# A change to a kernel

A Trainium2 kernel in raw Bass. Each change is traced through the code before it is run; then its result is given, and at the end why.

## The inputs

From the reference program:

~~~python
D_MODEL = 1024
BATCH = 1
SEQ = 256
DEPTH = 2
N_A_LAYERS = DEPTH // 2
N_B_LAYERS = DEPTH - N_A_LAYERS
LRU_WIDTH = D_MODEL * 3 // 2
LRU_BLOCKS = 16
LRU_BLOCK_W = LRU_WIDTH // LRU_BLOCKS
CONV_WIDTH = 4
LRU_C = 8.0
N_Q_HEADS = 16
N_KV_HEADS = 2
GROUP = N_Q_HEADS // N_KV_HEADS
HEAD_DIM = 64
ATT_WIDTH = N_Q_HEADS * HEAD_DIM
WINDOW = 128
BLOCK = 128
EPS = 1e-6
DEPTH_2 = 1
N_HEADS_MOBA = 8
N_HEADS_SB = 8
D_MOBA = N_HEADS_MOBA * HEAD_DIM
D_SB = N_HEADS_SB * HEAD_DIM
MOBA_BLOCK = 256
MOBA_TOP_K = 3
Q_CHUNK = 128
ROPE_THETA = 500000.0
ROPE_DIM = HEAD_DIM // 4
D_FF = 2816
FFN_RES = 0.5
D_IN = 3 * D_MOBA + 3 * D_SB + 2 * D_MODEL
NEG = -1e30
_drawn_inputs = setup_inputs
def setup_inputs(seed=0):
    out = dict(first_inputs(seed))
    for name, value in second_inputs(seed + 1).items():
        if name != "x":
            out[name + "_2"] = value
    return out
def setup_inputs(seed=0):
    import zlib
    import numpy as np
    out = dict(_drawn_inputs(seed))
    spreads = {}
    factors = {'a_norm_g': 5.197,
     'a_gate_r_b': 8.0,
     'a_gate_i_b': 8.0,
     'kv_norm_g': 8.0,
     'k_norm_g': 8.0,
     'b_norm_g': 8.0,
     'q_norm_g': 8.0,
     'sinks': 41.343,
     'ffn1_norm_2': 21.744,
     'mix_norm_2': 21.824,
     'b_gate_2': 200.0,
     'ffn2_norm_2': 23.864}
    for name, (base, spread) in spreads.items():
        noise = np.random.default_rng([zlib.crc32(name.encode()), seed]).standard_normal(out[name].shape)
        drawn = base * np.exp(spread * noise) if base else spread * noise
        out[name] = __import__('jax').numpy.asarray(drawn.astype(out[name].dtype))
    for name, factor in factors.items():
        out[name] = (out[name] * factor).astype(out[name].dtype)
    return out
~~~

## The kernel

This version passes the check below. Parts that the changes do not touch are left out, as marked.

~~~python
from contextlib import ExitStack
import numpy as np
import concourse.bass as bass
from concourse import mybir
F32 = mybir.dt.float32
F32R = mybir.dt.float32r
I32 = mybir.dt.int32
ACT = mybir.ActivationFunctionType
ALU = mybir.AluOpType
AX = mybir.AxisListType
P = 128
T = 256
TB = T // P
D = 1024
KD = D // P
LRU = 1536
LT = LRU // P
LB = 96
LG = 4
CONV = 4
LRU_C = 8.0
HD = 64
NQ = 16
NH = 8
DFF = 2816
FT = DFF // P
EPS = 1e-6
SCALE = HD ** -0.5
FFN_RES = 0.5
SLOPES = [float(np.float32(2.0 ** (-8.0 * (h + 1) / NQ))) for h in range(NQ)]
SC = T + P
BIG = 1e30
TWO_PI = 2.0 * np.pi
ROUND = 1.5 * 2.0 ** 23
TURN_1 = 6.28125
TURN_2 = float(np.float32(np.round((TWO_PI - TURN_1) * 2.0 ** 19) / 2.0 ** 19))
TURN_PARTS = [TURN_1, TURN_2, TWO_PI - TURN_1 - TURN_2]
# ... lines 38 to 47 stand in the diff
def half_of(chunk):
    return 2 * chunk + 2 * sum(h <= 2 * chunk + 2 * g for g, h in enumerate(H_RI))
CONV_W, CONV_B, BR, BI, LAM = 0, 48, 60, 72, 84
ROWS_A = 96
KV_G, B_G, F1_G, MIX_G, F2_G, FIN_G, B_GATE, K_G, Q_G = 0, 8, 16, 24, 32, 40, 48, 64, 65
ROWS_B = 66
ROT = 8
IDENT, TRI, DIST, CMASK, SBMASK, FREQ = 0, 128, 256, 512, 768, 1152
N_CONST = FREQ + ROT
HEAD_ROOT = {5: (0, 1), 6: (2,), 8: (3,)}
HEAD_TURN = {6: (0, 1), 8: (2,), 9: (3,), 11: (4,)}
LAG = 4
MIX_TURN = {5: 0, 6: 1, 9: 2, 10: 3}
MIX_TWO = ((4, 5), (7, 0), (4, 5))
MOBA_FILL = [1] * 12
STICK_FILL = [1, 2, 2, 1, 1, 2, 1, 1, 2, 1, 0, 2, 0]
def fill(counts, first, r):
    return range(first + sum(counts[:r]), first + sum(counts[:r + 1]))
def swa_bank(s):
    return 0 if s == 2 else 4 if s >= 5 else 4 + s % 2
def turn_bank(n):
    return 3 if n == 3 else 6 + n % 2
def score_bank(n):
    return (0, 1, 5, 7)[n % 4] if n < NQ else (0, 1, 2, 3, 0, 1, 6, 7)[n - NQ]
def stick_bank(n):
    return (0, 1, 2, 3, 0, 1, 6, 7)[n]
POOL_SUMS = []
DVE_SUMS = [1, 2, 3, 4]
MERGED = [(0, 1), (1, 1), (2, 2), (4, 2), (6, 2)]
WARM = (8, 3)
TOKEN_BANKS = [(0, 0), (0, 1), (1, 0), (1, 1)]
def ffn_two(n, j, u):
    return ((3, 1), (2, 0))[j][u] if n == 0 and j < 2 else 2 - 2 * (j % 2) + u
# ... lines 81 to 103 left out
def build(nc, I, out):
    ctx = ExitStack()
    with ctx:
        def sb(name, shape, dt=F32):
            return ctx.enter_context(nc.sbuf_tensor(name, shape, dt))
        def sem(name):
            return ctx.enter_context(nc.semaphore(name))
        stage = sb("stage", [P, 2, 2, HALF])
        w_hi = sb("w_hi", [P, RING, HALF], F32R)
        w_lo = sb("w_lo", [P, RING, HALF], F32R)
        gate_st = sb("gate_st", [P, 2, 2, GATE_COLS])
        xres = sb("xres", [P, KD, T])
        acts = sb("acts", [P, 30, 2, T], F32R)
        a_hi, a_lo = acts[:, :, 0, :], acts[:, :, 1, :]
# ... lines 118 to 122 left out
        par_a = sb("par_a", [P, ROWS_A])
        par_b = sb("par_b", [P, ROWS_B])
        con = sb("con", [P, N_CONST])
        ones = sb("ones", [P, P])
        eps = sb("eps", [P, 1])
        pos = sb("pos", [P, TB], I32)
        angle = sb("angle", [P, 3, TB * ROT])
        sink = sb("sink", [P, NQ])
        cosine = sb("cosine", [P, TB, 2 * ROT])
        sine = sb("sine", [P, TB, 2 * ROT])
        half_pi = sb("half_pi", [P, 1])
        q_gain = sb("q_gain", [P, 1])
        lam = sb("lam", [P, 8, LT])
        n_ms = sb("n_ms", [P, TB])
        n_std = sb("n_std", [P, TB])
        n_rstd = sb("n_rstd", [P, TB])
        spread = sb("spread", [P, T])
        fin_gain = sb("fin_gain", [P, D])
        fin_ms, fin_ba = sb("fin_ms", [P, 4]), sb("fin_ba", [P, TB])
        head_sq = sb("head_sq", [P, 5 * 8])
        head_std = sb("head_std", [P, 5 * 8])
        head_inv = sb("head_inv", [P, 5 * 8])
        top = sb("top", [P, 2 * (NQ + NH)])
        ntop = sb("ntop", [P, 2 * (NQ + NH)])
        rsum = sb("rsum", [P, 2 * (NQ + NH)])
        rden = sb("rden", [P, 2 * (NQ + NH)])
        two = [ctx.enter_context(nc.psum_tensor(f"bank{2 * b}", [P, 2, 512], F32)) for b in range(4)]
        bank = [two[b // 2][:, b % 2, :] for b in range(8)]
        def tiles(t, n=1):
            return arena[:, t:t + n, :].rearrange("p t n -> p (t n)")
        flat = arena[:, :, :].rearrange("p t n -> p (t n)")
        SQ, XNF = 24, 32
# ... lines 155 to 161 stand in the diff
        rows_n_in, rows_a_in, rows_b_in = sem("rows_n_in"), sem("rows_a_in"), sem("rows_b_in")
# ... lines 163 to 168 stand in the diff
        std_ready, rstd_ready, rb_ready, rb_sb = sem("std_ready"), sem("rstd_ready"), sem("rb_ready"), sem("rb_sb")
        xn_ready, xh_ready, xl_ready = sem("xn_ready"), sem("xh_ready"), sem("xl_ready")
        xh_second = sem("xh_second")
        par_t, par_ready, lam_e, lam_step, lam_ready = (
            sem(n) for n in ("par_t", "par_ready", "lam_e", "lam_step", "lam_ready"))
        conv_b, conv_s, conv_x, xbh, xbl = sem("conv_b"), sem("conv_s"), sem("conv_x"), sem("xbh"), sem("xbl")
        ri_sig = sem("ri_sig")
        lru_a, lru_t, lru_aa, lru_m, lru_s, lru_bx, lru_b, lru_h, lru_silu = (
            sem(n) for n in ("lru_a", "lru_t", "lru_aa", "lru_m", "lru_s", "lru_bx", "lru_b", "lru_h", "lru_silu"))
        gate_raw, y_f, y_hi, y_lo = sem("gate_raw"), sem("y_f"), sem("y_hi"), sem("y_lo")
        qg_ready, sink_col = sem("qg_ready"), sem("sink_col")
        hn_inv = sem("hn_inv")
        v_raw, tok_raw = sem("v_raw"), sem("tok_raw")
        sq_add, sq_sum, sq_half = sem("sq_add"), sem("sq_sum"), sem("sq_half")
        q_raw, hn_sq, hn_sum, hn_std, hn_tok, hn_turn, hn_done = (
            sem(n) for n in ("q_raw", "hn_sq", "hn_sum", "hn_std", "hn_tok", "hn_turn", "hn_done"))
        bias_ready, s_done, s_max, s_neg, p_exp, den_inv, p_norm, p_last, t_done, t_out, o_done, o_out = (
            sem(n) for n in ("bias_ready", "s_done", "s_max", "s_neg", "p_exp", "den_inv", "p_norm", "p_last",
                             "t_done", "t_out", "o_done", "o_out"))
        ff_g, ff_u, m_val = sem("ff_g"), sem("ff_u"), sem("m_val")
        ff_low, ff_add, down_low = sem("ff_low"), sem("ff_add"), sem("down_low")
        silu_b, gate_up, yb_f, yb_hi, yb_lo = (sem(n) for n in ("silu_b", "gate_up", "yb_f", "yb_hi", "yb_lo"))
        ff_silu, ff_f, ff_hi, ff_lo = sem("ff_silu"), sem("ff_f"), sem("ff_hi"), sem("ff_lo")
        trig_s, trig_r, trig_abs, trig_ready = sem("trig_s"), sem("trig_r"), sem("trig_abs"), sem("trig_ready")
        m_raw, rope_a, rope_done = sem("m_raw"), sem("rope_a"), sem("rope_done")
        rope_turn, rope_out = sem("rope_turn"), sem("rope_out")
        z_done, z_sb, sb_abs, sb_exp, sb_ln, sp_done, c_done, d_done, w_exp = (
            sem(n) for n in ("z_done", "z_sb", "sb_abs", "sb_exp", "sb_ln", "sp_done", "c_done", "d_done", "w_exp"))
        sp_hi, sp_lo, tri_in = sem("sp_hi"), sem("sp_lo"), sem("tri_in")
        ym_hi, ym_lo, g_sig = sem("ym_hi"), sem("ym_lo"), sem("g_sig")
        br_done, mg_a, mg_b, mg_f, mg_hi, mg_lo = (
            sem(n) for n in ("br_done", "mg_a", "mg_b", "mg_f", "mg_hi", "mg_lo"))
        fin_acc, fin_sq, fin_g, fin_bias, fin_std, fin_inv = (
            sem(n) for n in ("fin_acc", "fin_sq", "fin_g", "fin_bias", "fin_std", "fin_inv"))
        fin_gain_in, fin_a, fin_d, out_done = sem("fin_gain_in"), sem("fin_a"), sem("fin_d"), sem("out_done")
        def source(n):
            for g, h in enumerate(H_RI):
                if n in (h, h + 1):
                    return (gate_st, gate_hi)[g // 2][:, g % 2, n - h, :], gate_in[g // 2], 16 * 2 * len(GATE_PIECES)
# ... lines 208 to 213 left out
        def score_buf(n):
            at = 24 * T + n % (LAG + 1) * (SC + 2)
            return flat[:, at:at + SC + 2]
# ... lines 217 to 219 left out
        def prob_t(n):
            after = 24 * T + (LAG + 1) * (SC + 2)
            six = (after, after + SC, 59 * T, 59 * T + SC, 38 * T, 45 * T)
            at = six[n % 6]
            return flat[:, at:at + SC]
# ... lines 225 to 230 left out
        def stick_two(n):
            two_parts = acts[:, 16 + 2 * (n % 2):18 + 2 * (n % 2), :, :].rearrange("p k s t -> p (k s t)")
            return two_parts[:, 0:SC], two_parts[:, SC:2 * SC]
        tri, all_ones = acts[:, 24, 0, 0:P], acts[:, 24, 0, P:T]
# ... lines 235 to 249 left out
        def _(sp):
            xt = I["x"].rearrange("o (b p) d -> p (o b) d", p=P)
            for tb in range(TB):
                sp.dma_start(x_tok[:, tb, :], xt[:, tb, :]).then_inc(x_in[tb], 16)
            def load(chunk, src, first=None):
                n = src.shape[1] // 2
                for h in range(2):
                    if first is not None:
                        sp.wait_ge(w_done, first + h)
                    sp.dma_start(stage[:, chunk % 2, h, :].rearrange("p (b n) -> p b n", b=n),
# ... lines 260 to 265 left out
                return half_of(chunk) + 1
            def stream(chunk, n, view):
                j = 0
                while j < n and chunk + j < C_G + 2:
                    load(chunk + j, view(j), split(chunk + j - 2) if chunk + j >= 2 else None)
                    j += 1
                turns = (n - j) // 2
                if turns > 1:
                    base = split(chunk + j - 2)
                    with sp.Fori(0, turns) as i:
                        for b in range(2):
                            load(chunk + j + b, view(i * 2 + (j + b)), base + 2 * b + i * 4)
                    j += 2 * turns
                for r in range(j, n):
                    load(chunk + r, view(r), split(chunk + r - 2))
            def pairs(chunk, wa, wb):
                base = split(chunk - 2)
                with sp.Fori(0, DFF // T) as i:
                    load(chunk, col(wa, i), base + i * 4)
                    load(chunk + 1, col(wb, i), base + 2 + i * 4)
            def col_pairs(chunk, n, w):
                base = split(chunk - 2)
                with sp.Fori(0, n) as i:
                    for b in range(2):
                        load(chunk + b, w.rearrange("(k p) n -> p k n", p=P)[:, 4 * b:4 * b + 4, bass.ds(i * (2 * T), 2 * T)],
                             base + 2 * b + i * 4)
            w_in, w_out = I["a_w_in"][0], I["a_w_out"][0]
            load(C_X, col(w_in, 0))
            for first, name, n in ((CONV_B, "a_conv_b", LT), (BR, "a_gate_r_b", LT), (BI, "a_gate_i_b", LT),
                                   (LAM, "a_lambda", LT)):
                sp.dma_start(rows_a[first:first + n, :], I[name].rearrange("o (k p) -> (o k) p", p=P))\
                    .then_inc(rows_a_in, 16)
# ... lines 298 to 305 stand in the diff
            stream(C_Q, 8, lambda j: col(I["b_w_in"][0], j))
            stream(C_BO, 4, lambda j: row(I["b_w_out"][0], j))
            pairs(C_F1, I["ffn1_w_gate_2"][0], I["ffn1_w_up_2"][0])
            stream(C_D1, 11, lambda j: row(I["ffn1_w_down_2"][0], j))
            col_pairs(C_MIX, 3, I["w_in_2"][0])
            stream(C_MIX + 6, 14, lambda j: col(I["w_in_2"][0], j + 6))
            stream(C_BR, 2, lambda j: row(I["w_branch_moba_2"][0], j))
            stream(C_BR + 2, 2, lambda j: row(I["w_branch_sb_2"][0], j))
            stream(C_WO, 4, lambda j: row(I["w_out_2"][0], j))
            pairs(C_F2, I["ffn2_w_gate_2"][0], I["ffn2_w_up_2"][0])
            stream(C_D2, 11, lambda j: row(I["ffn2_w_down_2"][0], j))
            o = out.rearrange("o (b p) (h n) -> (o b) h p n", p=P, h=2)
            for q in range(4):
                sp.wait_ge((fin_a, fin_d)[q % 2], q // 2 + 1)
                sp.dma_start(o[q // 2, q % 2], tiles(8 + 2 * q, 2)).then_inc(out_done, 16)
            sp.wait_ge(out_done, 64)
        @block.gpsimd
        def _(pool):
            pool.memset(ones[:, :], 1.0).then_inc(set_done, 1)
# ... lines 325 to 331 stand in the diff
                    blocks = I[name][0].rearrange("(g b) i j -> b i g j", b=4)
                    for b, r, n, p, c in GATE_PIECES:
                        pool.dma_start(place[p:p + n, :, w, c:c + LB], blocks[b, r:r + n, 2 * pair:2 * pair + 2, :])\
                            .then_inc(gate_in[pair], 16)
            for first, name, n in ((F1_G, "ffn1_norm_2", KD), (MIX_G, "mix_norm_2", KD), (F2_G, "ffn2_norm_2", KD),
                                   (B_GATE, "b_gate_2", 2 * KD), (B_G, "b_norm_g", KD)):
                pool.dma_start(rows_b[first:first + n, :], I[name].rearrange("o (k p) -> (o k) p", p=P))\
                    .then_inc(rows_b_in, 16)
            for first, name in ((KV_G, "kv_norm_g"), (FIN_G, "final_norm_2")):
                pool.dma_start(rows_b[first:first + KD, :], I[name].rearrange("(k p) -> k p", p=P))\
                    .then_inc(rows_b_in, 16)
            for h in range(2):
                pool.dma_start(rows_b[K_G:K_G + 1, h * HD:(h + 1) * HD], I["k_norm_g"].rearrange("(o d) -> o d", o=1))\
                    .then_inc(rows_b_in, 16)
                pool.dma_start(rows_b[Q_G:Q_G + 1, h * HD:(h + 1) * HD], I["q_norm_g"]).then_inc(rows_b_in, 16)
            pool.dma_start(con[:, P:N_CONST], I["constants"][:, P:N_CONST]).then_inc(con_in, 16)
# ... lines 348 to 354 stand in the diff
                    .then_inc(lru_bx, 1)
            for g in range(LG):
                pool.wait_ge(lru_a, g + 1)
                pool.wait_ge(lru_bx, g + 1)
                pool.tensor_tensor(tiles(XB + 3 * g, 3), tiles(AA + 3 * g, 3), tiles(AA + 3 * g, 3), ALU.mult)\
                    .then_inc(lru_aa, 1)
            def square_sums(n):
                def plus(a, b, w):
                    pool.tensor_tensor(tiles(SQ + a, w), tiles(SQ + a, w), tiles(SQ + b, w), ALU.add).then_inc(sq_add, 1)
                pool.wait_ge(xl_ready, KD * (n + 2))
                pool.wait_ge(sq_ready, 4 * n)
                done = 3 * POOL_SUMS.index(n)
                plus(0, 2, 2)
                plus(4, 6, 2)
                pool.wait_ge(sq_add, done + 2)
                plus(0, 4, 2)
                pool.wait_ge(sq_add, done + 3)
                pool.tensor_tensor(tiles(SQ), tiles(SQ), tiles(SQ + 1), ALU.add).then_inc(sq_sum, 1)
            def normalise(n):
                pool.wait_ge(den_inv, n + 1)
                for q, s in enumerate(score_parts(n, 0)):
                    pool.tensor_scalar(s, s, rden[:, 2 * n + q:2 * n + q + 1], 1.0, ALU.mult, ALU.mult).then_inc(p_norm, 1)
            def sinks_beside(n):
                s = score_buf(n)
                pool.tensor_copy(s[:, P:P + 1], sink[:, n:n + 1])
                pool.tensor_copy(s[:, SC + 1:SC + 2], sink[:, n:n + 1]).then_inc(sink_col, 1)
            pool.wait_ge(con_in, 16)
            pool.wait_ge(hn_done, 1)
            pool.wait_ge(sink_in, 16)
            for r in range(-3, NQ + 2):
                if 0 <= r + 2 < NQ:
                    sinks_beside(r + 2)
# ... lines 387 to 393 left out
            pool.dma_start(fin_gain[:, :], I["final_norm_2"].rearrange("(o d) -> o d", o=1).to_broadcast([P, D]))\
# ... lines 395 to 402 left out
        def _(pe):
            SPLIT = ((w_hi, a_hi), (w_hi, a_lo), (w_lo, a_hi))
            def passes(dst, slot, c, k, start, stop):
                for n, (w, a) in enumerate(SPLIT):
                    mm = pe.matmul(dst, w[:, slot, c:c + P],
                                   a[:, k, :] if isinstance(k, int) else a[:, bass.ds(k, 1), :],
                                   start=start and n == 0, stop=stop and n == 2, skip_group_check=True)
                return mm
            def by_token(dst, slot, c, n, k, tb, start, stop):
                for i, (w, a) in enumerate(SPLIT):
                    mm = pe.matmul(dst, a[:, k, tb * P:(tb + 1) * P], w[:, slot, c:c + n],
                                   start=start and i == 0, stop=stop and i == 2, skip_group_check=True)
                return mm
            def turn_ahead(k):
# ... lines 417 to 421 left out
                if k == 2:
                    pe.wait_ge(par_ready, 1)
# ... lines 424 to 426 left out
            def col_half(chunk, h, b, first_tile=0, normed=None, ready=None, token=False):
# ... lines 428 to 432 left out
                for kk in range(4):
# ... lines 434 to 441 left out
                    if token:
                        for tb in range(TB):
                            mm = by_token(bank[b][:, tb * T:(tb + 1) * T], half % RING, kk * T, T,
                                          first_tile + k, tb, k == 0 and tb == 0, k == KD - 1)
                        continue
                    for m in range(2):
                        mm = passes(bank[b][:, m * T:(m + 1) * T], half % RING, kk * T + m * P,
                                    first_tile + k, k == 0 and m == 0, k == KD - 1)
                mm.then_inc(ring_free, 1)
            def wide_half(chunk, h, p, normed=None, ready=None):
                half = half_of(chunk) + h
                pe.wait_ge(w_done, half + 1 if ready is None else ready)
                for kk in range(4):
# ... lines 455 to 457 left out
                    for m in range(2):
                        c = kk * T + m * P
                        if k == 0:
                            pe.matmul(two[p][:, m, :], w_hi[:, half % RING, c:c + P], wide(acts[:, k, :, :]),
                                      start=True, stop=False, skip_group_check=True)
                        mm = pe.matmul(two[p][:, m, 0:T], w_lo[:, half % RING, c:c + P], a_hi[:, k, :],
                                       start=False, stop=False, skip_group_check=True)
                        if k:
                            mm = pe.matmul(two[p][:, m, :], w_hi[:, half % RING, c:c + P], wide(acts[:, k, :, :]),
                                           start=False, stop=k == KD - 1, skip_group_check=True)
                mm.then_inc(ring_free, 1)
            def token_piece(chunk, j, banks, normed=None):
                half = half_of(chunk) + j
                pe.wait_ge(w_done, half + 1)
                for kk in range(2):
# ... lines 473 to 475 left out
                    for tb in range(TB):
                        mm = by_token(bank[banks[tb]][:, :], half % RING, kk * 2 * T, 2 * T, k, tb, k == 0, k == KD - 1)
# ... lines 478 to 481 left out
            def row_half(chunk, h, k, acc=(0, 1, 2, 3), first=False, last=None, ready=None, later=None):
                half = half_of(chunk) + h
                pe.wait_ge(w_done, half + 1 if ready is None else ready)
                for m in range(KD):
                    if later is not None and m == KD // 2:
                        pe.wait_ge(*later)
                    mm = passes(bank[acc[m // 2]][:, (m % 2) * T:(m % 2 + 1) * T], half % RING, m * P, k,
                                first and m % 2 == 0, last is not None)
# ... lines 490 to 494 left out
            def row_by_token(half, k, tb, h):
                slot, t, c = half % RING, slice(tb * P, (tb + 1) * P), slice(h * 512, (h + 1) * 512)
                for w, a in ((w_hi, a_lo), (w_lo, a_hi), (w_hi, a_hi)):
                    mm = pe.matmul(token_bank(tb, h)[:, :], a[:, k, t], w[:, slot, c], start=False, stop=w is w_hi and a is a_hi,
                                   skip_group_check=True)
                return mm
            def down_by_token(c_down, first):
                pe.wait_ge(x_ready, 20)
                for tb, h in TOKEN_BANKS:
                    for q in range(4):
                        pe.matmul(token_bank(tb, h)[:, q * P:(q + 1) * P], xres[:, 4 * h + q, tb * P:(tb + 1) * P], ident,
                                  is_transpose=True, start=q == 0, stop=False, skip_group_check=True)
                for c in range(10):
                    pe.wait_ge(ff_lo, first + c + 1)
# ... lines 509 to 514 left out
                pe.wait_ge(ff_lo, first + 11)
# ... lines 516 to 520 left out
            def row_tail(chunk, k, acc=(0, 1, 2, 3), last=None):
                half = half_of(chunk)
                pe.wait_ge(w_done, half + 2)
                for b in range(4):
                    for h in range(2):
                        for m in (2 * b, 2 * b + 1):
                            mm = passes(bank[acc[b]][:, (m % 2) * T:(m % 2 + 1) * T], (half + h) % RING, m * P, k + h,
# ... lines 528 to 532 left out
            def down_unit(half, k, m, start=False, stop=False):
                w, b = slice(m * P, (m + 1) * P), bank[down_bank(m)]
                both = wide(acts[:, k, :, :]) if isinstance(k, int) else acts[:, bass.ds(k, 1), :, :]
                high = a_hi[:, k, :] if isinstance(k, int) else a_hi[:, bass.ds(k, 1), :]
                pe.matmul(b[:, :], w_hi[:, half % RING, w], both, start=start, stop=False, skip_group_check=True)
                return pe.matmul(b[:, 0:T], w_lo[:, half % RING, w], high, start=False, stop=stop, skip_group_check=True)
            def mean_squares(n, b):
                pe.wait_ge(sq_sum, n)
                for tb in range(TB):
                    mm = pe.matmul(bank[b][:, tb:tb + 1], tiles(SQ)[:, tb * P:(tb + 1) * P], ones[:, 0:1],
                                   start=True, stop=True)
                mm.then_inc(ms_ready, 1)
            def roots(n, b):
                pe.wait_ge(rstd_ready, n + 1)
                for tb in range(TB):
                    mm = pe.matmul(bank[b][:, tb * P:(tb + 1) * P], n_rstd[:, tb:tb + 1].to_broadcast([P, P]),
                                   ident, start=True, stop=True)
                mm.then_inc(rb_ready, 1)
            def warm(n):
                for _ in range(n):
                    pe.matmul(bank[4][:, 0:P], ones[:, :], ones[:, :], start=True, stop=True)
            pe.wait_ge(set_done, 1)
            warm(WARM[0])
            pe.wait_ge(id_in, 16)
            pe.wait_ge(rows_n_in, 16)
            pe.transpose(bank[7][:, 0:KD], rows_n[:, :], con[0:KD, IDENT:IDENT + KD]).then_inc(par_t, 1)
            for tb in range(TB):
                pe.wait_ge(x_in[tb], 16)
                for m in range(KD):
                    c = (m % 2) * T + tb * P
                    mm = pe.transpose(bank[m // 2][:, c:c + P], x_tok[:, tb, m * P:(m + 1) * P], ident)
                    if tb == 1 and m % 2:
                        mm.then_inc(acc_done, 1)
            warm(WARM[1])
            turn_ahead(0)
# ... lines 568 to 588 stand in the diff
                    pe.wait_ge(par_ready, 1)
                if c >= 2:
                    pe.wait_ge(conv_x, 2 * (c - 1))
                col_chunk(C_X + c, 4 + c % 2, normed=0)
                if c == 0:
                    pe.wait_ge(rows_a_in, 16 * 5)
                    pe.transpose(bank[7][:, 0:ROWS_A], rows_a[:, :], con[0:ROWS_A, IDENT:IDENT + ROWS_A])\
                        .then_inc(par_t, 1)
                if c == 3:
                    pe.wait_ge(x_ready, 4)
                    gates(0)
            for g in range(1, LG):
                gates(g)
            pe.wait_ge(conv_x, LT)
            for c in range(6):
                if c == 2:
                    pe.wait_ge(ri_sig, 2 * LG)
                if c >= 3:
                    pe.wait_ge(gate_raw, c - 2)
                col_chunk(C_G + c, gate_bank(c))
                if c == 2:
                    pe.wait_ge(rows_b_in, 16 * 11)
                    pe.transpose(bank[6][:, 0:ROWS_B], rows_b[:, :], con[0:ROWS_B, IDENT:IDENT + ROWS_B])\
                        .then_inc(par_t, 1)
            for c in range(5):
                for h in range(2):
                    pe.wait_ge(y_lo, (2 * c + h) // 3 + 1)
                    row_half(C_AO + c, h, 8 + 2 * c + h, first=c == 0 and h == 0)
            pe.wait_ge(y_lo, LG)
            row_tail(C_AO + 5, 18, last=acc_done)
            def head_turn(n):
                pe.wait_ge(hn_tok, n + 1)
# ... lines 621 to 671 left out
            def turn(n):
# ... lines 673 to 681 left out
                for c in range(3):
                    at = c * P + (c > 0)
                    mm = pe.transpose(bank[2 + n % 2][:, c * P:(c + 1) * P], p[:, at:at + P], ident)
                mm.then_inc(t_done, 1)
            def values_of_two(n, o, v, w):
                c = (n // 2 % 2) * T
                for i in range(2):
                    pe.matmul(bank[o][i * HD:(i + 1) * HD, c:c + T], v[i][0], w[i][:, 0:T], start=True, stop=False,
                              skip_group_check=True)
                for i in range(2):
                    pe.matmul(bank[o][i * HD:(i + 1) * HD, c + P:c + T], v[i][1], w[i][:, T:SC], start=False, stop=True,
                              skip_group_check=True).then_inc(o_done, 1)
            def gated_out(c, h):
# ... lines 695 to 698 left out
                row_half(C_BO + c, h, 8 + 2 * c + h, acc=(0, 1, 4, 5), first=c == 0 and h == 0,
# ... lines 700 to 703 left out
            for g in range(6):
# ... lines 705 to 712 left out
                if g >= 2:
                    first = 4 * g - 8
                    pe.wait_ge(t_out, first + 4)
# ... lines 716 to 719 left out
                    kv = first // 8 * HD
                    v = [vt[:, tb * P + kv:tb * P + kv + HD] for tb in range(TB)]
                    for n in (first, first + 2):
# ... lines 723 to 741 left out
            def ffn(n, c_pair, c_down, normed):
                first = n * (FT // 2)
                def pair(j, i=0, normed=None):
# ... lines 745 to 758 left out
                pair(0, normed=normed)
                pair(1)
                pair(2)
                with pe.Fori(0, (FT // 2 - 3) // 2) as i:
                    pair(3, i)
                    pair(4, i)
                if n == 1:
                    down_by_token(c_down, first)
# ... lines 767 to 775 left out
                for part in ((4, 5, 6, 7), (0, 1, 2, 3)):
                    if part[0] == 0:
                        pe.wait_ge(ff_add, FT)
                    for h in range(2):
                        for m in part:
                            mm = down_unit(base + h, 8 + h, m, start=h == 0)
                        if part[0] == 0:
# ... lines 783 to 802 left out
            VALUES = (4, 5, 10, 11)
            def mix_half(j):
# ... lines 805 to 814 left out
                if h == 0 and c >= 9:
                    p = c - 2
                    before = sum(v < p for v in VALUES)
                    if p in VALUES:
                        pe.wait_ge(m_val, before + 1)
                    else:
                        pe.wait_ge(m_raw, p - before + 1)
# ... lines 822 to 863 left out
            for r in range(NH + 5):
# ... lines 865 to 881 left out
                if 2 <= r < NH + 2:
# ... lines 883 to 891 left out
                    pe.matmul(sums[:, 0:SC], tri, sp_h, start=True, stop=False, skip_group_check=True)
                    pe.matmul(sums[:, P:T], all_ones, sp_h[:, T:SC], start=False, stop=False, skip_group_check=True)
                    pe.wait_ge(sp_lo, n + 1)
                    pe.matmul(sums[:, 0:SC], tri, sp_l, start=False, stop=False, skip_group_check=True)
                    pe.matmul(sums[:, P:T], all_ones, sp_l[:, T:SC], start=False, stop=True, skip_group_check=True)\
# ... lines 897 to 901 left out
                    pe.wait_ge(ym_lo, h // 4 + 1)
                    pe.wait_ge(z_sb, NH)
                    for a in (h, h + 2):
                        values_of_two(a, 6 + h // 4,
                                      [[v[:, tb * 512 + i * HD:tb * 512 + (i + 1) * HD] for tb in range(TB)]
                                       for i in (a, a + 1)], [stick_z(a), stick_z(a + 1)])
                for j in fill(STICK_FILL, 24, r):
                    mix_half(j)
            pe.wait_ge(d_done, NH)
            for c in range(2):
                for h in range(2):
                    row_half(C_BR + c, h, 8 + 2 * c + h, first=c == 0 and h == 0, last=br_done if c and h else None)
            pe.wait_ge(m_raw, 16)
            pe.wait_ge(ym_lo, 4)
            for c in range(2):
                for h in range(2):
                    row_half(C_BR + 2 + c, h, 12 + 2 * c + h, acc=(4, 5, 6, 7), first=c == 0 and h == 0,
                             last=br_done if c and h else None)
            pe.wait_ge(mg_a, 4)
            for c in range(3):
                for h in range(2):
                    pe.wait_ge(mg_lo, sum(t <= 2 * c + h for t, _ in MERGED))
                    row_half(C_WO + c, h, 16 + 2 * c + h, first=c == 0 and h == 0)
            pe.wait_ge(mg_lo, len(MERGED))
            row_tail(C_WO + 3, 22, last=acc_done)
            ffn(1, C_F2, C_D2, normed=5)
        @block.scalar
        def _(act):
            def f(out_, in_, func, **kw):
                return nc.scalar.activation(out_, in_, func, **kw)
            def hi(n, i=0, step=0):
                if n >= half_of(C_END):
# ... lines 934 to 939 stand in the diff
            def root(n):
                act.wait_ge(ms_ready, TB + n)
                f(n_std[:, :], bank[{2: 6, 4: 4}.get(n, 2)][:, 0:TB], ACT.Sqrt, scale=1.0 / D, bias=eps[:, 0:1])\
                    .then_inc(std_ready, 1)
            def gained_hi(s, dst, k):
                f(a_hi[:, dst + k, :], xres[:, k, :], ACT.Identity, scale=GAINS[s][:, k:k + 1])\
                    .then_inc(xh_second if s == 2 else xh_ready, 1)
            def norm(n, half, sets):
                act.preload_act_table(ACT.Sqrt)
                for h in range(2):
                    hi(half + h)
                def squares(b):
                    f(tiles(SQ + 2 * b, 2), wide(xres[:, 2 * b:2 * b + 2, :]), ACT.Square).then_inc(sq_ready, 1)
                for b in range(4):
                    act.wait_ge(x_ready, 4 * n + b + 1)
                    for k in (2 * b, 2 * b + 1):
                        gained_hi(*sets[0], k)
                    if b == (1 if n == 3 else 3):
                        hi(half + 2)
                    if n == 3:
                        if b in (0, 2):
                            squares(b // 2)
                    elif len(sets) == 1:
                        squares(b)
                    elif b:
                        for k in (2 * b - 2, 2 * b - 1):
                            gained_hi(*sets[1], k)
                if len(sets) > 1:
                    gained_hi(*sets[1], KD - 2)
                    gained_hi(*sets[1], KD - 1)
                hi(half + 3)
                if n == 3:
# ... lines 972 to 977 left out
            act.dma_start(ident, I["constants"][:, IDENT:IDENT + P]).then_inc(id_in, 16)
            act.dma_start(rows_n[:, :], I["a_norm_g"].rearrange("o (k p) -> (o k) p", p=P)).then_inc(rows_n_in, 16)
# ... lines 980 to 983 left out
            act.wait_ge(set_done, 2)
# ... lines 985 to 996 left out
            f(w_hi[:, 0, 0:2 * T], stage[:, 0, 0, 0:2 * T], ACT.Copy).then_inc(w_first_hi, 1)
            act.wait_ge(rstd_ready, 1)
            rooted_x(1)
            act.wait_ge(par_ready, 1)
            normalised_hi(0)
            f(w_hi[:, 0, 2 * T:HALF], stage[:, 0, 0, 2 * T:HALF], ACT.Copy).then_inc(hi_done, 1)
# ... lines 1003 to 1020 left out
            gate_end = {H_RI[g] + 1: g for g in range(LG)}
            for n in range(half_of(C_G)):
# ... lines 1023 to 1031 left out
                if n in x_end:
                    c = x_end[n]
                    if c == 0:
                        act.wait_ge(par_ready, 2)
# ... lines 1036 to 1045 left out
                if n in gate_end:
                    g = gate_end[n]
                    for q in range(6):
# ... lines 1049 to 1052 left out
                        if q % 3 == 2:
                            y.then_inc(ri_sig, 1)
            def decay(g):
                act.wait_ge(ri_sig, 2 * g + 1)
                for m in range(3):
                    t = 3 * g + m
                    s = f(tiles(AA + t), tiles(RR + t), ACT.Exp, scale=lam[:, 7, t:t + 1])
# ... lines 1060 to 1068 left out
            for g in range(LG):
# ... lines 1070 to 1155 left out
            def softmax_exp(n, sinks):
# ... lines 1157 to 1159 left out
                for q, s in enumerate(score_parts(n, sinks)):
                    at = slice(2 * n + q, 2 * n + q + 1)
                    e = f(s, s, ACT.Exp, bias=ntop[:, at], accum_out=rsum[:, at])
# ... lines 1163 to 1210 left out
            def ffn(n, c_pair, c_down):
                first, base = n * (FT // 2), half_of(c_pair) + 4
                def pair(j, i=0):
# ... lines 1214 to 1229 left out
                    act.wait_ge(ff_g, first + j + 1 + i * 2)
# ... lines 1231 to 1236 left out
                    act.wait_ge(ff_f, first + j + 1 + i * 2)
                    f(a_hi[:, bass.ds(i * 4 + (8 + 2 * j), 2) if j >= 3 else slice(8 + 2 * j, 10 + 2 * j), :],
                      each(tiles(44 + 2 * (j % 2), 2)), ACT.Copy).then_inc(ff_hi, 1)
                for j in range(3):
                    pair(j)
                with act.Fori(0, (FT // 2 - 3) // 2) as i:
                    pair(3, i)
                    pair(4, i)
# ... lines 1245 to 1262 left out
            def mix_values(c):
# ... lines 1264 to 1269 left out
                for tb in range(TB):
                    at = 20 * T + tb * 512 + (c % 2) * T
                    v = f(flat[:, at:at + T], bank[4 + c % 2][:, tb * T:(tb + 1) * T], ACT.Identity,
# ... lines 1273 to 1332 left out
            for i, (t, n) in enumerate(MERGED):
# ... lines 1334 to 1367 left out
        def _(dve):
            def lo(n, i=0, step=0):
# ... lines 1370 to 1374 left out
                dve.tensor_tensor(w_lo[:, n % RING, 0:w], src, w_hi[:, n % RING, 0:w].bitcast(F32), ALU.subtract)\
                    .then_inc(w_done, 1)
            def low(dst, src, n):
                return dve.tensor_tensor(a_lo[:, dst:dst + n, :], each(src), a_hi[:, dst:dst + n, :].bitcast(F32), ALU.subtract)
# ... lines 1379 to 1398 left out
            def gained_lo(s, dst, k):
# ... lines 1400 to 1403 left out
                dve.scalar_tensor_tensor(a_lo[:, dst + k, :], xres[:, k, :], GAINS[s][:, k:k + 1],
                                         a_hi[:, dst + k, :].bitcast(F32), ALU.mult, ALU.subtract).then_inc(xl_ready, 1)
# ... lines 1406 to 1441 left out
            dve.tensor_copy(par_n[:, :], bank[7][:, 0:KD]).then_inc(par_ready, 1)
# ... lines 1443 to 1449 left out
            dve.wait_ge(par_ready, 1)
# ... lines 1451 to 1461 left out
            dve.tensor_tensor(w_lo[:, 0, 0:2 * T], stage[:, 0, 0, 0:2 * T], w_hi[:, 0, 0:2 * T].bitcast(F32), ALU.subtract)\
# ... lines 1463 to 1468 left out
            dve.tensor_tensor(w_lo[:, 0, 2 * T:HALF], stage[:, 0, 0, 2 * T:HALF], w_hi[:, 0, 2 * T:HALF].bitcast(F32),
# ... lines 1470 to 1477 left out
            dve.tensor_copy(par_a[:, :], bank[7][:, 0:ROWS_A]).then_inc(par_ready, 1)
            dve.wait_ge(par_ready, 2)
            lo(3)
            def xb_lo(c):
                dve.wait_ge(xbh, c + 1)
                low(8 + 2 * c, tiles(XB + 2 * c, 2), 2).then_inc(xbl, 1)
# ... lines 1484 to 1546 left out
            def lru_scan(t):
                dve.wait_ge(lru_b, t // 3 + 1)
                dve.wait_ge(lru_a, t // 3 + 1)
                s = dve.tensor_tensor_scan(tiles(XB + t), tiles(AA + t), tiles(II + t), 0.0, ALU.mult, ALU.add)
# ... lines 1551 to 1613 left out
            dve.tensor_copy(par_b[:, :], bank[6][:, 0:ROWS_B]).then_inc(par_ready, 1)
            dve.wait_ge(par_ready, 3)
# ... lines 1616 to 1659 left out
            def masked_max(n, bias, floor):
# ... lines 1661 to 1664 left out
                for q, (c, w) in enumerate(((0, P), (P, T))):
# ... lines 1666 to 1691 left out
            def normalise_last(n):
                dve.wait_ge(den_inv, n + 1)
                for q, s in enumerate(score_parts(n, 0)):
# ... lines 1695 to 1748 left out
            def angles():
# ... lines 1750 to 1762 left out
                for part in TURN_PARTS:
                    step(dve.scalar_tensor_tensor(r, turns, -part, r, ALU.mult, ALU.add))
                dve.tensor_scalar(r, r, -PI_LOW, PI_LOW, ALU.max, ALU.min).then_inc(trig_r, 1)
            def ffn(n, c_pair, c_down):
                first, base = n * (FT // 2), half_of(c_pair) + 4
                def pair(j, i=0):
# ... lines 1769 to 1800 left out
                    dve.wait_ge(ff_silu, first + j + 1 + i * 2)
                    dve.wait_ge(ff_u, first + j + 1 + i * 2)
# ... lines 1803 to 1805 left out
                    dve.wait_ge(ff_hi, first + j + 1 + i * 2)
                    if j < 3:
                        low(8 + 2 * j, hid, 2).then_inc(ff_lo, 1)
                    else:
                        at = bass.ds(i * 4 + (8 + 2 * j), 2)
                        dve.tensor_tensor(a_lo[:, at, :], each(hid), a_hi[:, at, :].bitcast(F32), ALU.subtract)\
                            .then_inc(ff_lo, 1)
                for j in range(3):
                    pair(j)
                with dve.Fori(0, (FT // 2 - 3) // 2) as i:
                    pair(3, i)
                    pair(4, i)
# ... lines 1818 to 2002 left out
_INS = ["x", "a_norm_g", "a_w_in", "a_conv_w", "a_conv_b", "a_gate_r_w", "a_gate_r_b", "a_gate_i_w", "a_gate_i_b",
# ... lines 2004 to 2021 left out
~~~

## The check

Each version is built for the chip and then run in the instruction-level simulator with its race detector on. The run must end, and the outputs must be finite and agree with the reference within bounds. A version can fail by a data race, a semaphore race, a deadlock, NaN or inf, wrong values, a read of memory that it has not written, or a refusal by the build. The simulator fills memory that was never written with NaN and refuses most reads of bytes that still belong to an earlier tile.

## Change 1, to the kernel above

~~~diff
--- before.py
+++ after.py
@@ -38,10 +38,14 @@
 PI_LOW = float(np.nextafter(np.float32(np.pi), np.float32(0)))
 HALF = 4 * T
 RING = 4
-GATE_COLS = 896
-GATE_TILES = [(0, 0, 0), (1, 0, 256), (0, 1, 128), (1, 1, 384), (2, 1, 640), (1, 2, 512), (2, 2, 768)]
-GATE_PIECES = [(0, 0, 96, 0, 0), (1, 0, 32, 96, 96), (1, 32, 64, 0, 256 + 96),
-               (2, 0, 64, 64, 256 + 192), (2, 64, 32, 0, 640 + 64), (3, 0, 96, 32, 640 + 160)]
+GATE_COLS = 768
+GATE_MAIN, GATE_REST = [0, 512, 256], [384, 128, 640]
+GATE_PIECES = [(0, 0, 96, 0, 0), (1, 0, 32, 96, 96), (1, 32, 64, 0, 384 + 96),
+               (2, 0, 64, 64, 512 + 64), (2, 64, 32, 0, 128 + 64), (3, 0, 96, 32, 256 + 32)]
+GATE_AGAIN = [(1, 32, 64, 64, 384 + 96, 0, 32), (1, 0, 32, 64, 128, 32, 64),
+              (2, 64, 32, 32, 128 + 64, 0, 64), (2, 0, 64, 0, 640, 64, 32)]
+STACK = [(1, 0, 32, 0, 2, 0), (1, 96, 32, 0, 0, 96), (1, 32, 32, 1, 2, 0), (1, 64, 32, 1, 0, 96),
+         (0, 0, 64, 0, 1, 0), (0, 64, 64, 1, 1, 0), (2, 64, 64, 0, 1, 64), (2, 0, 64, 1, 1, 64)]
 C_X, C_G, C_AO, C_KV, C_Q, C_BG, C_BO, C_F1, C_D1 = 0, 6, 12, 18, 19, 23, 27, 31, 53
 C_MIX, C_BR, C_WO, C_F2, C_D2, C_END = 64, 84, 88, 92, 114, 125
 H_RI = [8, 14, 16, 18]
@@ -155,7 +159,10 @@
         x_tok = tiles(12, 8).rearrange("p (b d) -> p b d", b=TB)
         x_rst = tiles(XNF, 8).rearrange("p (b d) -> p b d", b=TB)
         XB, GATE, RR, II, AA = 0, 12, 24, 36, 48
-        gate_hi = tiles(AA, 14).rearrange("p (g w n) -> p g w n", g=2, w=2)
+        gate_hi = tiles(AA, 12).rearrange("p (g w n) -> p g w n", g=2, w=2)
+        def stacked(g, m):
+            n = 3 * g + m
+            return acts[:, 20 + n // 2, n % 2, :]
         x_in, con_in = [sem(f"x_in{tb}") for tb in range(TB)], sem("con_in")
         xs_a, xs_d, xt_done, w_first, w_first_hi, ms_part = (
             sem(n) for n in ("xs_a", "xs_d", "xt_done", "w_first", "w_first_hi", "ms_part"))
@@ -163,6 +170,7 @@
         pos_in, sink_in, id_in = sem("pos_in"), sem("sink_in"), sem("id_in")
         stage_in = [sem(f"stage_in{q}") for q in range(4)]
         gate_in = [sem("gate_in0"), sem("gate_in1")]
+        gate_two, stack_done = [sem("gate_two0"), sem("gate_two1")], sem("stack_done")
         set_done = sem("set_done")
         hi_done, w_done, ring_free = sem("hi_done"), sem("w_done"), sem("ring_free")
         acc_done, x_ready, sq_ready, ms_ready = sem("acc_done"), sem("x_ready"), sem("sq_ready"), sem("ms_ready")
@@ -298,8 +306,17 @@
             sp.dma_start(rows_a[CONV_W:CONV_W + CONV * LT, :],
                          I["a_conv_w"].rearrange("o c (k p) -> (o c k) p", p=P)).then_inc(rows_a_in, 16)
             load(C_X + 1, col(w_in, 1))
+            def gate_again(pair):
+                sp.wait_ge(set_done, 4 + pair)
+                for w, name in enumerate(("a_gate_r_w", "a_gate_i_w")):
+                    blocks = I[name][0].rearrange("(g b) i j -> b i g j", b=4)
+                    for b, r, n, p, c, j0, jn in GATE_AGAIN:
+                        sp.dma_start((gate_st, gate_hi)[pair][p:p + n, :, w, c:c + jn],
+                                     blocks[b, r:r + n, 2 * pair:2 * pair + 2, j0:j0 + jn]).then_inc(gate_two[pair], 16)
             for j in range(2, 6):
                 load(C_X + j, col(w_in, j), split(C_X + j - 2))
+                if j < 4:
+                    gate_again(j - 2)
             stream(C_G, 6, lambda j: col(w_in, j + 6))
             stream(C_AO, 6, lambda j: row(w_out, j))
             stream(C_KV, 1, lambda j: col(I["w_kv"], j))
@@ -325,7 +342,7 @@
             pool.memset(eps[:, :], EPS).then_inc(set_done, 1)
             pool.memset(half_pi[:, :], float(np.pi / 2)).then_inc(set_done, 1)
             pool.memset(gate_st[:, :, :, :], 0.0).then_inc(set_done, 1)
-            pool.memset(tiles(AA, 14), 0.0).then_inc(set_done, 1)
+            pool.memset(tiles(AA, 12), 0.0).then_inc(set_done, 1)
             for pair, place in enumerate((gate_st, gate_hi)):
                 pool.wait_ge(set_done, 4 + pair)
                 for w, name in enumerate(("a_gate_r_w", "a_gate_i_w")):
@@ -348,7 +365,14 @@
             pool.dma_start(pos[:, :], I["positions_2"].rearrange("o (b p) -> p (o b)", p=P),
                            allow_slow_non_contiguous=True).then_inc(pos_in, 16)
             pool.dma_start(sink[:, :], I["sinks"].to_broadcast([P, NQ])).then_inc(sink_in, 16)
-            pool.wait_ge(xbl, 6)
+            for g in range(LG):
+                pool.wait_ge(xbl, (3 * g + 2) // 2 + 1)
+                for i, (m, p, n, part, k, at) in enumerate(STACK):
+                    if g or i:
+                        pool.wait_ge(stack_done, len(STACK) * g + i)
+                    pool.tensor_copy(stacked(g, m)[p:p + n, :], acts[at:at + n, 8 + 3 * g + k, part, :].bitcast(F32))\
+                        .then_inc(stack_done, 1)
+            pool.wait_ge(stack_done, len(STACK) * LG)
             for g in range(LG):
                 pool.wait_ge(ri_sig, 2 * g + 2)
                 pool.tensor_tensor(tiles(II + 3 * g, 3), tiles(II + 3 * g, 3), tiles(XB + 3 * g, 3), ALU.mult)\
@@ -568,21 +592,29 @@
             turn_ahead(1)
             def gates(g):
                 banks = ((0, 1, 2), (3, 6, 7))[g % 2]
+                pe.wait_ge(xbl, (3 * g + 2) // 2 + 1)
+                if g == 1:
+                    pe.wait_ge(par_ready, 2)
+                if g >= 2:
+                    pe.wait_ge(ri_sig, 2 * (g - 1))
+                def place(w, m):
+                    q = 3 * w + m
+                    return bank[banks[q // 2]][:, (q % 2) * T:(q % 2 + 1) * T], q % 2 == 0
                 for w in range(2):
                     half = H_RI[g] + w
                     pe.wait_ge(w_done, half + 1)
-                    if w == 0:
-                        pe.wait_ge(xbl, (3 * g + 2) // 2 + 1)
-                        if g == 1:
-                            pe.wait_ge(par_ready, 2)
-                        if g >= 2:
-                            pe.wait_ge(ri_sig, 2 * (g - 1))
-                    done = [0, 0, 0]
-                    for k, m, c in GATE_TILES:
-                        q = 3 * w + m
-                        done[m] += 1
-                        mm = passes(bank[banks[q // 2]][:, (q % 2) * T:(q % 2 + 1) * T], half % RING, c, 8 + 3 * g + k,
-                                    done[m] == 1 and q % 2 == 0, done[m] == (2, 3, 2)[m])
+                    for m, c in enumerate(GATE_MAIN):
+                        dst, first = place(w, m)
+                        passes(dst, half % RING, c, 8 + 3 * g + m, first, False)
+                pe.wait_ge(stack_done, len(STACK) * (g + 1))
+                for w in range(2):
+                    half = H_RI[g] + w
+                    for m, c in enumerate(GATE_REST):
+                        dst, _ = place(w, m)
+                        pe.matmul(dst, w_hi[:, half % RING, c:c + P], stacked(g, m), start=False, stop=False,
+                                  skip_group_check=True)
+                        mm = pe.matmul(dst, w_lo[:, half % RING, c:c + P], stacked(g, m), start=False, stop=True,
+                                       skip_group_check=True)
                     mm.then_inc(ring_free, 1)
             for c in range(6):
                 if c == 1:
@@ -934,6 +966,9 @@
                     return
                 src, landed, count = source(n)
                 act.wait_ge(landed, count + i * (16 * step // 4))
+                for g, h in enumerate(H_RI):
+                    if n in (h, h + 1):
+                        act.wait_ge(gate_two[g // 2], 16 * 2 * len(GATE_AGAIN))
                 if n >= RING:
                     act.wait_ge(ring_free, n - RING + 1 + i * step)
                 f(w_hi[:, n % RING, 0:src.shape[-1]], src, ACT.Copy).then_inc(hi_done, 1)
~~~

### Trace

1. The diff, hunk by hunk.
- Constants: `GATE_COLS` 896 to 768, new `GATE_MAIN`, `GATE_REST`, `GATE_AGAIN`, `STACK`, moved `GATE_PIECES` columns.
- `gate_hi` shrinks to `tiles(AA, 12)`; `stacked(g, m)` is `acts[:, 20 + n // 2, n % 2, :]`, dtype float32r.
- New semaphores `gate_two0`, `gate_two1`, `stack_done`.
- SP: `gate_again(pair)`, 8 DMAs per pair into `gate_st` or `gate_hi`, after loads j = 2, 3.
- Pool: memset of 12 tiles.
- Pool: 8 `tensor_copy` per group into `stacked`, replacing `wait_ge(xbl, 6)`.
- PE `gates`: main passes for both w, a `stack_done` wait, then the rest matmuls; same banks.
- ACT `hi`: an added wait on `gate_two`.

2. Shapes. 12 tiles × 256 = 3072 = 2 × 2 × 768. The last column read is 640 + 128 = 768. A `GATE_AGAIN` piece is [n, 2, jn] on both sides, fp32 to fp32 as far as `gate_st` is declared, so SP needs no cast. Sizes agree.

3. Block structure. A group has 384 channels: b0 0–96, b1 96–192, b2 192–288, b3 288–384.
- m=0, columns 0–128: b0 on partitions 0–96, columns 0–96; b1 rows 0–32 on partitions 96–128 starting at column 96, 96 wide, so it spills into 128–192.
- m=1, columns 512–640: needs b1 rows 32–96 with outputs 32–96 on partitions 0–64 in columns 512–576. Piece `(1, 32, 64, 0, 480)` covers 480–576, so outputs 32–96 land at 512–576. b2 rows 0–64 sit on partitions 64–128 from 576, outputs 0–64 up to 640, spill to 672.
- m=2, columns 256–384: `(2, 64, 32, 0, 192)` covers 192–288, outputs 64–96 at 256–288; b3 on partitions 32–128 at 288–384.
The three diagonal blocks are complete.

4. Rest blocks against `STACK` (m, p, n, part, k, at).
- m=0, columns 384–512: weights at 480–512 on partitions 0–64 (piece) and 64–128 (again). The stack holds k=1 partitions 0–64, hi on 0–64, lo on 64–128. Those are b1 rows 32–96. Match.
- m=1, columns 128–256: partitions 0–32 hold b2 rows 64–96 at 192–256; 32–64 the same again; 64–96 b1 rows 0–32 outputs 32–96 at 128–192 again; 96–128 the spill. The stack holds k=2 hi, k=2 lo, k=0 lo (at 96), k=0 hi (at 96). Match.
- m=2, columns 640–768: b2 rows 0–64, outputs 64–96 at 640–672, on partitions 64–128 (spill) and 0–64 (again). The stack holds k=1 partitions 64–128, hi on 64–128, lo on 0–64. Match.
Every stacked tile is written on all 128 partitions; the two matmuls add w_hi and w_lo against hi and lo, one small term more than `SPLIT`.

5. Do the SP and Pool DMAs write the same bytes? Again pieces: partitions 64–128 × 480–512, 64–96 × 128–192, 32–64 × 192–256, 0–64 × 640–672. Pool pieces on those partitions start at 576, at 96 only on 96–128, at 288, or end at 576. Disjoint. SP waits `set_done` 4 and 5, the fourth and fifth memsets, which cover `gate_st` and `tiles(AA, 12)`.

6. `gate_two`. 2 × 4 DMAs × 16 = 128, equal to `16 * 2 * len(GATE_AGAIN)`, the full count. DVE `lo` reads the same source; its waits are left out. Load j=2 waits for `w_done` of halves 0–1, j=3 for halves 2–3, while ACT first needs `gate_two[0]` at half 8: no cycle.

7. PSUM flags. `start` falls on q = 0, 2, 4, the first write of each bank; q = 1, 3, 5 find clear bits and overwrite. The Trainium skill, PSUM — Partial Sum Buffer, allows this for disjoint columns. All starts precede the rest matmuls, which accumulate. The removed `if w == 0` waits reappear at the top.

8. Ring. `ring_free` still rises once per w, now after both halves. `H_RI` has four entries with the printed 8, 14, 16, 18, so PE needs `w_done` half+2 before freeing half; `hi(half+1)` needs `ring_free` ≥ half − 2, earlier halves only. For g=0 at c=3 the chunk's halves precede 8. No cycle there.

9. Pool copies. `xbl` thresholds are 2, 3, 5, 6; group 3 reads tiles 17–19, low parts written by `xb_lo(4)`, `xb_lo(5)`, count 6. `xb_lo` waits `xbh`, which covers the hi parts. Each copy waits for the previous count, 0 to 31, then 32, so the increments are ordered. The final group waits `xbl` 6, replacing the removed wait. `gates(0)` needs chunks 0–1 only; whether `xb_lo(1)` precedes gate-dependent DVE work is fixed by the earlier `xbl` wait with the same threshold.

10. Reuse of `acts` tiles 20–25 (n = 0..11). First writer is Pool, first reader PE after `stack_done` 8(g+1). Later writers: `tri` at tile 24, merges, FFN tiles, all after PE-dependent waits far later; their lines are partly left out. `y` writes tiles 8–19, which Pool reads; they follow `ri_sig`, and the gate matmuls follow `stack_done` of that group. Closed through PE.

11. Legality of partitions. Starts are 0, 32, 64, 96 with 32 partitions, or 0, 64 with 64. Five of the eight copies move data between partitions (for example 96→64, 0→32, 64→0). The Trainium skill, GPSIMD Engine Reference, states that core k works on its own 16 partitions for ordinary compute; whether an instruction with different input and output starts is refused, the Trainium skill does not say. This stays open.

12. Legality of dtype. The source carries `.bitcast(F32)`, the destination `stacked(g, m)[p:p + n, :]` stays float32r, so Pool performs an fp32 to float32r copy. ACT and DVE write float32r in printed lines; no printed Pool line does. The matmul operands are both float32r. Whether Pool may produce it, the Trainium skill does not say. The values are already rounded, so a permitted copy preserves them.

13. Row tiles. All new matmuls use 128 partitions and 128 columns, N = 256, so no row-tile bank conflict arises.

14. Weighing. Layout, semaphore counts, flags and DMA regions close on printed lines. No fault certain on every schedule was found. The open points are steps 11 and 12, which would show as a build refusal, and unseen DVE waits. The riskiest new access is PE reading `stacked(g, m)`, closed by `pe.wait_ge(stack_done, len(STACK) * (g + 1))`. The forecast is a pass, with a build refusal as the main alternative.

Verdict before the run: it passes the check (chance of passing: 66 in 100).

### Result

The version passed the check. It also gave the right result on a Trainium2 chip.

## Why change 1 passed

A near version failed with a data race:

~~~text
RaceCondition: Serialization hazard (Pool instruction with Q7 core 2 reading SBUF partitions 96-111 then Pool instruction with Q7 core 0 reading SBUF partitions 96-111): the earlier instruction is Pool instruction #49 and engine Pool is only synchronized with Pool instructions through #9 when the current instruction issues; two Q7 cores both reading, or both writing, the same 16 SBUF partitions at the same time can corrupt data and hang the Pool engine (seen on trn2 hardware). Make the Pool engine wait for the earlier instruction's completion before it issues the current one.
Earlier instruction:
[cut]
~~~

From that version to this one:

~~~diff
--- before.py
+++ after.py
@@ -45,8 +45,6 @@
 GATE_AGAIN = [(1, 32, 64, 64, 384 + 96, 0, 32), (1, 0, 32, 64, 128, 32, 64),
               (2, 64, 32, 32, 128 + 64, 0, 64), (2, 0, 64, 0, 640, 64, 32)]
-STACK = [[(0, 0, 64, 0, 1, 0), (2, 64, 64, 0, 1, 64), (1, 0, 32, 0, 2, 0), (1, 96, 32, 0, 0, 96)],
-         [(0, 64, 64, 1, 1, 0), (2, 0, 64, 1, 1, 64)],
-         [(1, 32, 32, 1, 2, 0), (1, 64, 32, 1, 0, 96)]]
-STACKED = sum(len(part) for part in STACK)
+STACK = [(1, 0, 32, 0, 2, 0), (1, 96, 32, 0, 0, 96), (1, 32, 32, 1, 2, 0), (1, 64, 32, 1, 0, 96),
+         (0, 0, 64, 0, 1, 0), (0, 64, 64, 1, 1, 0), (2, 64, 64, 0, 1, 64), (2, 0, 64, 1, 1, 64)]
 C_X, C_G, C_AO, C_KV, C_Q, C_BG, C_BO, C_F1, C_D1 = 0, 6, 12, 18, 19, 23, 27, 31, 53
 C_MIX, C_BR, C_WO, C_F2, C_D2, C_END = 64, 84, 88, 92, 114, 125
@@ -370,13 +368,10 @@
             for g in range(LG):
                 pool.wait_ge(xbl, (3 * g + 2) // 2 + 1)
-                before = STACKED * g
-                for group in STACK:
-                    if before:
-                        pool.wait_ge(stack_done, before)
-                    for m, p, n, part, k, at in group:
-                        pool.tensor_copy(stacked(g, m)[p:p + n, :], acts[at:at + n, 8 + 3 * g + k, part, :].bitcast(F32))\
-                            .then_inc(stack_done, 1)
-                    before += len(group)
-            pool.wait_ge(stack_done, STACKED * LG)
+                for i, (m, p, n, part, k, at) in enumerate(STACK):
+                    if g or i:
+                        pool.wait_ge(stack_done, len(STACK) * g + i)
+                    pool.tensor_copy(stacked(g, m)[p:p + n, :], acts[at:at + n, 8 + 3 * g + k, part, :].bitcast(F32))\
+                        .then_inc(stack_done, 1)
+            pool.wait_ge(stack_done, len(STACK) * LG)
             for g in range(LG):
                 pool.wait_ge(ri_sig, 2 * g + 2)
@@ -612,5 +607,5 @@
                         dst, first = place(w, m)
                         passes(dst, half % RING, c, 8 + 3 * g + m, first, False)
-                pe.wait_ge(stack_done, STACKED * (g + 1))
+                pe.wait_ge(stack_done, len(STACK) * (g + 1))
                 for w in range(2):
                     half = H_RI[g] + w
~~~

The weak place is the new Pool loop of eight `tensor_copy` per group, four of which move data between partitions. It holds because of `pool.wait_ge(stack_done, len(STACK) * g + i)`: every copy after the first waits for the completion of all earlier ones.

The near version waited only between batches of 4, 2 and 2 copies. The message says Q7 core 2 and then Q7 core 0 read partitions 96–111 unordered. Its last batch holds `(1, 32, 32, 1, 2, 0)` and `(1, 64, 32, 1, 0, 96)`; its middle batch holds `(0, 64, 64, 1, 1, 0)` and `(2, 0, 64, 1, 1, 64)`. Its first batch holds two reads of 96–111, `(2, 64, 64, 0, 1, 64)` with 64 partitions from 64 and `(1, 96, 32, 0, 0, 96)` with 32 from 96, with no wait between: the likely pair.

The rule comes from the message: two Q7 cores must not both read, or both write, the same 16 partitions at once, and it names partitions, not bytes. The Trainium skill, GPSIMD Engine Reference, states that consecutive Pool instructions are no barrier between cores. The near version on a chip: not run.

The trace in hindsight. The forecast was right, with its cause half seen. Step 9 found the per-copy wait, counts up to 31 and then 32, but credited it only with ordering increments, not with keeping Q7 cores off shared partitions. Step 14 named the PE read of `stacked(g, m)` as riskiest; the Pool copies were.

Step 5 is partly false: "start at 576, at 96 only on 96–128, at 288, or end at 576" omits b0 (partitions 0–96, columns 0–96) and the last rows of b2 (partitions 0–32, columns 192–288). Disjointness still holds.

Step 11 miscounts: four of the eight copies move data between partitions, those with `part` 1, not five. The build and chip result settle steps 11 and 12. Steps 6, 8, 9 and 10 rested on left-out lines.

To carry over. When a change adds consecutive Pool copies that start at different partitions from one another, list the 16-partition groups each one reads and writes.
